# Three-layer modulated transformer and conformer network over 256 tokens

A Trainium2 kernel in Tile, and a series of changes to it. Each change is traced through the code, then its result is given.

The kernel runs six stages over a resident `x` of 256 tokens by 1024 features: two attention and SwiGLU pairs, then a conformer convolution module and a convolutional feed-forward. Projection weights arrive by `nc.sync.dma_start` into `raw` tiles and are split into high and low F32R pieces, and `mm3` sums three TensorE products per block in PSUM. Attention blocks are Python generators that `step` and `advance` weave between the projections, and `project` then reads the attention output `O`. Modulation rows after the first two are formed in the background by `bg_step`, stored to the DRAM tile `scratch` and fetched as `coef` tiles. Tile orders the engines through the reads and writes of each tile and through the slots of each tag, with `bufs` setting how many tiles of a tag may be live.

## The inputs

The reference program's inputs, by name, type and shape:

~~~text
x: float32 [1, 256, 1024]
c: float32 [1, 1024]
rel_bias: float32 [32, 8]
ada_w: float32 [2, 1024, 6144]
ada_b: float32 [2, 6144]
norm_g: float32 [2, 4, 1024]
moba_w_qkv: float32 [1, 1024, 3072]
moba_w_o: float32 [1, 1024, 1024]
diff_w_qkv: float32 [1, 1024, 3072]
diff_w_o: float32 [1, 1024, 1024]
diff_lambda: float32 [1, 4, 64]
diff_subln_g: float32 [1, 128]
ffn_w_in: float32 [2, 1024, 5632]
ffn_w_out: float32 [2, 2816, 1024]
c_2: float32 [1, 1024]
mod_w_2: float32 [1, 1024, 6144]
mod_b_2: float32 [1, 6144]
norm_pre_mix_2: float32 [1, 1024]
norm_post_mix_2: float32 [1, 1024]
norm_pre_ffn_2: float32 [1, 1024]
norm_post_ffn_2: float32 [1, 1024]
a_pw1_w_2: float32 [1, 1024, 2048]
a_pw1_b_2: float32 [1, 2048]
a_dw_w_2: float32 [1, 31, 1024]
a_dw_b_2: float32 [1, 1024]
a_ln_g_2: float32 [1, 1024]
a_ln_b_2: float32 [1, 1024]
a_pw2_w_2: float32 [1, 1024, 1024]
a_pw2_b_2: float32 [1, 1024]
b_group_w_2: float32 [0, 4, 256, 256]
b_group_b_2: float32 [0, 1024]
b_scale_2: float32 [0, 1024]
c_in_w_2: float32 [0, 1024, 3072]
c_conv_w_2: float32 [0, 3, 1024]
c_out_w_2: float32 [0, 1024, 1024]
f_up_w_2: float32 [1, 1024, 5632]
f_dw_w_2: float32 [1, 3, 5632]
f_dw_b_2: float32 [1, 5632]
f_down_w_2: float32 [1, 2816, 1024]
~~~

## The kernel

This version passes the check below.

~~~python
import math
from contextlib import ExitStack
import numpy as np
import concourse.bass as bass
import concourse.tile as tile
from concourse import mybir
from concourse.masks import make_identity
from concourse._compat import with_exitstack
F32 = mybir.dt.float32
F32R = mybir.dt.float32r
AF = mybir.ActivationFunctionType
ALU = mybir.AluOpType
PSUM = bass.MemoryType.PSUM
DRAM = bass.MemoryType.DRAM
P = 128
S = 256
D = 1024
NH = 8
DH = 128
FF = 2816
NK = D // P
EPS = 1e-6
LN_EPS = 1e-5
CW = 31
N_BUCKETS = 32
MAX_DISTANCE = 2048
BIG = 1e30
DVE_TILES = 2
PE_TILES = tuple(range(DVE_TILES, D // P))
UW = S + CW
def bucket_rows():
    exact = N_BUCKETS // 2
    rel = np.maximum(255 - np.arange(384), 0)
    nf = np.maximum(rel, 1).astype(np.float32)
    large = exact + (np.log(nf / np.float32(exact)) / np.float32(math.log(MAX_DISTANCE / exact))
                     * np.float32(N_BUCKETS - exact)).astype(np.int32)
    large = np.minimum(large, N_BUCKETS - 1)
    b = np.where(rel < exact, rel, large)
    return (b[None, :] == np.arange(N_BUCKETS)[:, None]).astype(np.float32)
@with_exitstack
def net(ctx: ExitStack, tc: tile.TileContext, a, out):
    nc = tc.nc
    def pool(name, bufs, **kw):
        return ctx.enter_context(tc.tile_pool(name=name, bufs=bufs, **kw))
    one = pool("one", 1)
    rawp = pool("rawp", 4)
    hlp = pool("hlp", 8)
    coef = pool("coef", 3)
    two = pool("two", 2)
    work = pool("work", 10)
    small = pool("small", 4)
    big = pool("big", 1)
    acc = pool("acc", 4, space=PSUM)
    up = pool("up", 2, space=PSUM)
    tr = pool("tr", 2, space=PSUM)
    dram = pool("dram", 1, space=DRAM)
    spare = ["v", "oh", "ol"]
    def load(parts):
        if spare:
            raw = big.tile([P, 2048], F32, name="raw0", tag=spare.pop())
        else:
            raw = rawp.tile([P, 2048], F32, name="raw")
        for dst, src in parts(raw):
            nc.sync.dma_start(dst, src)
        return raw
    def parked(*tags):
        rooms = []
        for tag in tags:
            if tag == "q":
                for _ in range(2):
                    t = two.tile([P, 1024], F32R, name="park", tag=tag)
                    rooms.append(t)
            else:
                t = big.tile([P, 2, 1024], F32R, name="park", tag=tag)
                rooms += [t[:, 0, :], t[:, 1, :]]
        return rooms
    def split(raw, blocks=False, rooms=None):
        pieces = []
        for j in range(2):
            r = raw[:, 1024 * j:1024 * j + 1024]
            if rooms:
                h, l = rooms[2 * j], rooms[2 * j + 1]
            else:
                h = hlp.tile([P, 1024], F32R, name="h")
                l = hlp.tile([P, 1024], F32R, name="l")
            if blocks:
                r = raw.rearrange("p (k n) -> p k n", k=8)[:, :, j * P:j * P + P]
                h, l = (t.rearrange("p (k n) -> p k n", k=8) for t in (h, l))
            nc.scalar.activation(h, r, AF.Copy)
            for k in (slice(0, 4), slice(4, 8)) if blocks else (slice(0, 512), slice(512, 1024)):
                nc.vector.tensor_sub(l[:, k], r[:, k], h[:, k].bitcast(F32))
            pieces.append((h, l))
        return pieces
    def rows_unit(w, k0, c0, rooms=None):
        return split(load(lambda raw: [(
            raw.rearrange("p (k n) -> p k n", k=2),
            w[k0 * P:k0 * P + 256, c0:c0 + 1024].rearrange("(k p) n -> p k n", p=P))]), rooms=rooms)
    def cols_unit(w, cols):
        width = 256 // len(cols)
        def parts(raw):
            v = raw.rearrange("p (k n) -> p k n", k=8)
            return [(v[:, :, i * width:i * width + width],
                     w[:, c:c + width].rearrange("(k p) n -> p k n", p=P))
                    for i, c in enumerate(cols)]
        return split(load(parts), blocks=True)
    def half_unit(w, q, cols, rooms=None):
        def parts(raw):
            v = raw.rearrange("p (k n) -> p k n", k=4)
            return [(v[:, :, i * 256:i * 256 + 256],
                     w[512 * q:512 * q + 512, c:c + 256].rearrange("(k p) n -> p k n", p=P))
                    for i, c in enumerate(cols)]
        return [tuple(t.rearrange("p (k n) -> p k n", k=2) for t in hl) for hl in split(load(parts), rooms=rooms)]
    def mm3(ps, lh, ll, rh, rl, start, stop):
        nc.tensor.matmul(ps, lh, rh, start=start, stop=False, skip_group_check=True)
        nc.tensor.matmul(ps, lh, rl, start=False, stop=False, skip_group_check=True)
        nc.tensor.matmul(ps, ll, rh, start=False, stop=stop, skip_group_check=True)
    ident = one.tile([P, P], F32, name="ident")
    make_identity(nc, ident)
    ones32 = one.tile([P, 32], F32, name="ones32")
    nc.vector.memset(ones32, 1.0)
    mhalf = one.tile([P, 1], F32, name="mhalf")
    nc.gpsimd.memset(mhalf, -0.5)
    x = one.tile([P, 2, D], F32, name="x")
    def silu_vec(src, name):
        c = one.tile([P, 8], F32, name=name + "_v")
        nc.sync.dma_start(c, src.rearrange("(p k) -> p k", p=P))
        cs = one.tile([P, 8], F32, name=name + "_s")
        nc.scalar.activation(cs, c, AF.Silu)
        return cs
    c1 = silu_vec(a["c"][0], "c1")
    c2 = silu_vec(a["c_2"][0], "c2")
    def halves(t):
        return [t[:, 0:512], t[:, 512:1024]]
    def bcast(vec):
        return bass.AP(tensor=vec.tensor, offset=vec.offset, ap=[[0, P], [1, D]])
    def bcast_coef(vec):
        t = coef.tile([P, D], F32, name="coef")
        nc.sync.dma_start(t, bcast(vec))
        return t
    scratch = dram.tile([18, D], F32, name="scratch")
    bquad = one.tile([P, 256], F32, name="bquad")
    gquad = one.tile([P, 256], F32, name="gquad")
    for t in (bquad, gquad):
        nc.gpsimd.memset(t, 0.0)
    def load_quad(vec, t):
        nc.sync.dma_start(t.rearrange("(g r) n -> g r n", r=32)[:, 0, :], vec.rearrange("(g n) -> g n", g=4))
        return t
    def mod_load(w, j, r):
        return load(lambda raw: [(
            raw.rearrange("p (k n) -> p k n", k=2),
            w[:, j * D:j * D + D].rearrange("(p k) n -> p k n", k=8)[:, 2 * r:2 * r + 2, :])])
    def mod_sum(w, j, c, init=None):
        t = None
        for r in range(4):
            raw = mod_load(w, j, r)
            for kk in range(2):
                k = 2 * r + kk
                src = raw[:, 1024 * kk:1024 * kk + 1024]
                if k == 0:
                    t = one.tile([P, D], F32, name="gemv")
                if k == 0 and init is None:
                    nc.vector.tensor_scalar(t, src, c[:, 0:1], None, op0=ALU.mult)
                else:
                    nc.vector.scalar_tensor_tensor(t, src, c[:, k:k + 1], t if k else init, op0=ALU.mult, op1=ALU.add)
            yield t if r == 3 else None
    def mod_finish(ps, b, j, g, slot):
        bq = load_quad(b[j * D:j * D + D], bquad)
        row = work.tile([P, 256], F32, name="row", tag="w")
        nc.vector.tensor_add(row, ps, bq)
        if g is not None:
            gq = load_quad(g, gquad)
            if j % 3 == 1:
                nc.vector.scalar_tensor_tensor(row, row, 1.0, gq, op0=ALU.add, op1=ALU.mult)
            else:
                nc.vector.tensor_mul(row, row, gq)
        nc.sync.dma_start(scratch[slot].rearrange("(g n) -> g n", g=4),
                          row.rearrange("(g r) n -> g r n", r=32)[:, 0, :])
    jobs = []
    for layer in range(3):
        if layer < 2:
            w, b, c = a["ada_w"][layer], a["ada_b"][layer], c1
            gains = [a["norm_g"][layer, i] for i in range(4)]
        else:
            w, b, c = a["mod_w_2"][0], a["mod_b_2"][0], c2
            gains = [a[n][0] for n in ("norm_pre_mix_2", "norm_post_mix_2", "norm_pre_ffn_2", "norm_post_ffn_2")]
        g_of = {0: None, 1: gains[0], 2: gains[1], 3: None, 4: gains[2], 5: gains[3]}
        for j in (1, 0, 2, 4, 3, 5):
            jobs.append((w, b, j, g_of[j], layer * 6 + j, c))
    done = set()
    def background():
        for w, b, j, g, slot, c in jobs[2:]:
            for t in mod_sum(w, j, c):
                if t is not None:
                    ps = tr.tile([P, 512], F32, name="tr")
                    for q in range(4):
                        nc.tensor.matmul(ps[32 * q:32 * q + 32, 0:256], ones32, t[:, 256 * q:256 * q + 256],
                                         start=True, stop=True, tile_position=(0, 32 * q), skip_group_check=True)
                    mod_finish(ps[:, 0:256], b, j, g, slot)
                    done.add(slot)
                yield
    bg = background()
    plan = {"left": 0, "slots": 0}
    def bg_plan(steps, slots):
        plan.update(left=steps, slots=slots)
    def bg_step():
        if plan["slots"] <= 0:
            return
        n = -(-plan["left"] // plan["slots"])
        plan["slots"] -= 1
        plan["left"] -= n
        for _ in range(n):
            next(bg, None)
    def fetch(layer, j):
        slot = layer * 6 + j
        while slot not in done:
            next(bg)
        return bcast_coef(scratch[slot])
    def first_coefs():
        ones = two.tile([P, P], F32, name="ones", tag="kk")
        nc.vector.memset(ones, 1.0)
        banks = [[acc.tile([P, 512], F32, name="acc") for _ in range(2)] for _ in range(2)]
        rows = []
        for _ in range(2):
            r = two.tile([P, D], F32, name="brow", tag="q")
            nc.vector.memset(r, 0.0)
            rows.append(r)
        w, b, j, g, slot, c = jobs[0]
        for r in range(4):
            raw = mod_load(w, j, r)
            if r == 1:
                for i in range(2):
                    nc.sync.dma_start(rows[i][0:1, :], b[None, jobs[i][2] * D:jobs[i][2] * D + D])
            if r == 2:
                gain = bcast_coef(g)
            if r == 3:
                for h in range(2):
                    nc.sync.dma_start(x[:, h, :], a["x"][0, h * P:h * P + P, :])
            for kk in range(2):
                k = 2 * r + kk
                for n in range(2):
                    c0 = 1024 * kk + 512 * n
                    nc.tensor.matmul(banks[0][n], c[:, k:k + 1].to_broadcast([P, P]), raw[:, c0:c0 + 512],
                                     start=k == 0, stop=False)
        for n in range(2):
            nc.tensor.matmul(banks[0][n], ones, rows[0][:, 512 * n:512 * n + 512], start=False, stop=True)
        A = coef.tile([P, D], F32, name="coef")
        for n in range(2):
            sl = slice(512 * n, 512 * n + 512)
            nc.vector.scalar_tensor_tensor(A[:, sl], banks[0][n], 1.0, gain[:, sl], op0=ALU.add, op1=ALU.mult)
        w, b, j, g, slot, c = jobs[1]
        t = list(mod_sum(w, j, c, rows[1]))[-1]
        for n in range(2):
            nc.tensor.matmul(banks[1][n], ones, t[:, 512 * n:512 * n + 512], start=True, stop=True)
        return halves(A), banks[1]
    nb = big.tile([P, NH, S], F32, name="nb")
    def bias_tiles():
        tab = two.tile([N_BUCKETS, NH], F32, name="tab", tag="kk")
        nc.sync.dma_start(tab, a["rel_bias"])
        hot = two.tile([N_BUCKETS, 384], F32, name="hot", tag="kk")
        nc.sync.dma_start(hot, a["hot"])
        ps = tr.tile([P, 512], F32, name="tr")
        nc.tensor.matmul(ps[:NH, 0:384], tab, hot, start=True, stop=True)
        u = two.tile([NH, 384], F32, name="urow", tag="kk")
        nc.vector.tensor_scalar(u, ps[:NH, 0:384], -1.0, None, op0=ALU.mult)
        nc.vector.memset(u[:, 256:384], BIG)
        d = dram.tile([NH, 384], F32, name="biasrows")
        nc.sync.dma_start(d, u)
        flip = work.tile([P, P], F32, name="flip", tag="w")
        nc.sync.dma_start(flip, a["flip"])
        for i in range(NH // 2):
            t = two.tile([P, 2, S], F32, name="toep", tag="kk")
            nc.sync.dma_start(t, bass.AP(tensor=d.tensor, offset=d.offset + 768 * i, ap=[[1, P], [384, 2], [1, S]]))
            ps = tr.tile([P, 512], F32, name="tr")
            nc.tensor.matmul(ps, flip, t.rearrange("p h n -> p (h n)"), start=True, stop=True)
            nc.scalar.activation(nb[:, 2 * i:2 * i + 2, :].rearrange("p h n -> p (h n)"), ps, AF.Copy)
    lam_init = 0.8 - 0.6 * math.exp(-0.3 * 1)
    nlam = one.tile([P, 1], F32, name="nlam")
    def lam_col():
        v = a["diff_lambda"][0]
        t = two.tile([P, 4, 64], F32, name="lamv", tag="kk")
        nc.sync.dma_start(t, bass.AP(tensor=v.tensor, offset=v.offset, ap=[[0, P], [64, 4], [1, 64]]))
        e = small.tile([P, 2], F32, name="lame")
        j = two.tile([P, 64], F32, name="lamj", tag="kk")
        for i in range(2):
            nc.vector.scalar_tensor_tensor(j, t[:, 2 * i, :], 1.0, t[:, 2 * i + 1, :], op0=ALU.mult, op1=ALU.mult,
                                           accum_out=e[:, i:i + 1])
        ex = small.tile([P, 2], F32, name="lamx")
        nc.scalar.activation(ex, e, AF.Exp)
        df = small.tile([P, 1], F32, name="lamd")
        nc.vector.tensor_sub(df, ex[:, 1:2], ex[:, 0:1])
        nc.vector.tensor_scalar(nlam, df, -lam_init, None, op0=ALU.add)
    vcol = one.tile([P, 41], F32, name="vcol")
    fcol = one.tile([P, 4, 44], F32, name="fcol")
    dcol = one.tile([P, DVE_TILES, CW], F32, name="dcol")
    def columns():
        r1 = two.tile([41, P], F32, name="rowsa", tag="kk")
        at = 0
        for v, n in ((a["a_pw1_b_2"][0], 16), (a["a_dw_b_2"][0], 8), (a["a_ln_g_2"][0], 8),
                     (a["a_ln_b_2"][0], 8), (a["diff_subln_g"][0], 1)):
            nc.sync.dma_start(r1[at:at + n, :], v.rearrange("(k p) -> k p", p=P))
            at += n
        ps = tr.tile([P, 512], F32, name="tr")
        nc.tensor.transpose(ps[:, :41], r1, ident[:41, :41])
        nc.vector.tensor_copy(vcol, ps[:, :41])
        nc.vector.tensor_scalar(vcol[:, 40:41], vcol[:, 40:41], 1.0 - lam_init, None, op0=ALU.mult)
        for i in range(4):
            rf = two.tile([44, P], F32, name="rowsf", tag="kk")
            v = a["f_dw_b_2"][0] if i == 3 else a["f_dw_w_2"][0, i]
            nc.sync.dma_start(rf, v.rearrange("(k p) -> k p", p=P))
            ps = tr.tile([P, 512], F32, name="tr")
            nc.tensor.transpose(ps[:, :44], rf, ident[:44, :44])
            nc.vector.tensor_copy(fcol[:, i, :], ps[:, :44])
        rd = two.tile([CW, DVE_TILES * P], F32, name="rowsd", tag="kk")
        nc.sync.dma_start(rd, a["a_dw_w_2"][0, :, 0:DVE_TILES * P])
        ps = tr.tile([P, 512], F32, name="tr")
        for t in range(DVE_TILES):
            nc.tensor.transpose(ps[:, t * CW:t * CW + CW], rd[:, t * P:t * P + P], ident[:CW, :CW])
        nc.vector.tensor_copy(dcol.rearrange("p t k -> p (t k)"), ps[:, :DVE_TILES * CW])
    sel = one.tile([P, 32], F32, name="sel")
    taps = one.tile([P, 8, 32], F32, name="taps")
    conv_lhs = {}
    def conv_taps():
        w = a["a_dw_w_2"][0]
        for j in range(4):
            rows = slice(32 * j, 32 * j + 32)
            nc.vector.tensor_copy(sel[rows, :], ident[rows, rows])
        for i in range(2):
            r = work.tile([P, 4, 32], F32, name="tapr", tag="w")
            if i == 1:
                nc.vector.memset(r[96:128, 3, :], 0.0)
            for q in range(4):
                m = 4 * i + q
                n = min(4, CW - 4 * m)
                nc.sync.dma_start(r[32 * q:32 * q + 32, 0:n, :],
                                  bass.AP(tensor=w.tensor, offset=w.offset + 4 * m * D, ap=[[32, 32], [D, n], [1, 32]]))
            ps = tr.tile([P, 512], F32, name="tr")
            nc.tensor.transpose(ps[:, 0:P], r.rearrange("p j c -> p (j c)"), ident)
            nc.vector.tensor_copy(taps[:, 4 * i:4 * i + 4, :].rearrange("p m t -> p (m t)"), ps[:, 0:P])
    def conv_weights(ts):
        for t in ts:
            i = PE_TILES.index(t)
            if i < 4:
                if i % 2 == 0:
                    base = big.tile([P, 2, 8, 4, 32], F32, name="dwl", tag=("oh", "ol")[i // 2])
                d = base[:, i % 2]
            elif i == 4:
                d = one.tile([P, 8, 4, 32], F32, name="dwl4", tag="gemv")
            else:
                d = coef.tile([P, 8, 4, 32], F32, name="dwl5", tag="coef")
            for m in range(8):
                nc.vector.tensor_tensor(d[:, m], taps[:, m, 4 * t:4 * t + 4].unsqueeze(2).to_broadcast([P, 4, 32]),
                                        sel[:, None, :].to_broadcast([P, 4, 32]), op=ALU.mult)
            conv_lhs[t] = d
    b_pw1, b_dw, ln_g, ln_b, subg = (vcol[:, i:j] for i, j in ((0, 16), (16, 24), (24, 32), (32, 40), (40, 41)))
    def squares(ss, i, src):
        junk = one.tile([P, 512], mybir.dt.bfloat16, name="junk")
        nc.scalar.activation(junk, src, AF.Square, scale=1.0 / 32, accum_out=ss[:, i:i + 1])
    def rstd_of(ss):
        v = small.tile([P, 1], F32, name="var")
        nc.gpsimd.tensor_scalar(v, ss[:, 0:1], ss[:, 1:2], EPS, op0=ALU.add, op1=ALU.add)
        r = small.tile([P, 1], F32, name="rstd")
        nc.gpsimd.tensor_tensor(r, v, mhalf, op=ALU.pow)
        return r
    def scaled(src, by):
        ss = small.tile([P, 2], F32, name="ss")
        ts = []
        for n in range(2):
            squares(ss, n, src[n])
            t = two.tile([P, 512], F32, name="hn")
            nc.vector.tensor_mul(t, src[n], by[n])
            ts.append(t)
        return ts, rstd_of(ss)
    def residual(h, ys, gate):
        ts, r = scaled(ys, halves(gate))
        for n in range(2):
            sl = slice(512 * n, 512 * n + 512)
            nc.vector.scalar_tensor_tensor(x[:, h, sl], ts[n], r, x[:, h, sl], op0=ALU.mult, op1=ALU.add)
    def new_T(name):
        th = big.tile([P, NK, S], F32R, name=name + "h")
        tl = big.tile([P, NK, S], F32R, name=name + "l")
        return th, tl
    def norm_T(h, scale, shift, T):
        ts, r = scaled(halves(x[:, h, :]), scale)
        for n, t in enumerate(ts):
            nc.vector.scalar_tensor_tensor(t, t, r, shift[n], op0=ALU.mult, op1=ALU.add)
        for n, t in enumerate(ts):
            ps = tr.tile([P, 512], F32, name="tr")
            for q in range(4):
                nc.tensor.transpose(ps[:, q * P:q * P + P], t[:, q * P:q * P + P], ident)
            v = ps.rearrange("p (k n) -> p k n", k=4)
            dst = [u[:, 4 * n:4 * n + 4, h * P:h * P + P] for u in T]
            nc.scalar.activation(dst[0], v, AF.Copy)
            nc.vector.tensor_sub(dst[1], v, dst[0].bitcast(F32))
    def tok(T, k, h):
        return [t[:, k, h * P:h * P + P] for t in T]
    def rows_matmul(ps, T, unit, k0, h, nk, ns=(0, 1)):
        last = k0 + 2 == nk
        order = [(i, n) for n in ns for i in range(2)] if last else [(i, n) for i in range(2) for n in ns]
        for i, n in order:
            lh, ll = tok(T, k0 + i, h)
            wh, wl = unit[i]
            sl = slice(512 * n, 512 * n + 512)
            mm3(ps[n], lh, ll, wh[:, sl], wl[:, sl], k0 + i == 0, k0 + i == nk - 1)
    def project(T, w, c0, tags=(), between=None, early=0):
        ps = [[acc.tile([P, 512], F32, name="acc") for _ in range(2)] for _ in range(2)]
        units = []
        for u in range(4):
            units.append(rows_unit(w, 2 * u, c0, parked(*tags) if u == 0 else None))
            bg_step()
            if u == 3:
                for e in range(early):
                    rows_matmul(ps[1], T, units[e], 2 * e, 1, NK)
                    between(3 + e)
            rows_matmul(ps[0], T, units[u], 2 * u, 0, NK)
            if between and u < 3:
                between(u)
        yield 0, ps[0]
        for n in range(2):
            for u in range(early, 4):
                rows_matmul(ps[1], T, units[u], 2 * u, 1, NK, (n,))
        yield 1, ps[1]
    def cols_matmul(ps, T, unit, between=None):
        for b, (wh, wl) in enumerate(unit):
            for k in range(NK):
                mm3(ps[:, b, :], wh[:, k, :], wl[:, k, :], T[0][:, k, :], T[1][:, k, :], k == 0, k == NK - 1)
            if between:
                between()
    def lead(T, w, cols, count):
        units, tiles = [], []
        def half(j, h):
            ps = up.tile([P, 512], F32, name="up")
            for i, (wh, wl) in enumerate(units[j]):
                for kk in range(2):
                    k = 2 * i + kk
                    lh, ll = tok(T, k, h)
                    mm3(ps, lh, ll, wh[:, kk, :], wl[:, kk, :], k == 0, k == NK - 1)
            nc.scalar.activation(tiles[j][:, h, :], ps, AF.Copy)
        for j in range(count):
            units.append([pc for q in range(2) for pc in half_unit(
                w, q, [c + 256 * j for c in cols], parked("v", "nb") if j == q == 0 else None)])
            t = two.tile([P, 2, 512], F32, name="led", tag="q")
            tiles.append(t)
            half(j, 0)
        for j in range(count):
            half(j, 1)
            for b in range(2):
                ps = tr.tile([P, 512], F32, name="tr")
                for i in range(2):
                    for h in range(2):
                        c0 = 256 * i + 128 * b
                        nc.tensor.transpose(ps[:, 256 * i + 128 * h:256 * i + 128 * h + 128],
                                            tiles[j][:, h, c0:c0 + 128], ident)
                yield ps.rearrange("p (b n) -> p b n", b=2)
    def col_blocks(T, w, cols, n, count=2):
        yield from lead(T, w, cols, count)
        for t in range(2 * count, n):
            ps = up.tile([P, 512], F32, name="up")
            pv = ps.rearrange("p (b n) -> p b n", b=2)
            cols_matmul(pv, T, cols_unit(w, [c + t * P for c in cols]))
            yield pv
    def block(diff, h, blk, q, kk, v, T):
        nk = P * (blk + 1)
        qs = slice(blk * P, blk * P + P)
        vs = slice(h * DH, h * DH + DH)
        nc2 = 2 if diff else 1
        ps = up.tile([P, 512], F32, name="up")
        mn = small.tile([P, 2], F32, name="mn")
        sm = small.tile([P, 2], F32, name="sm")
        e = []
        for c in range(nc2):
            sc = slice(c * nk, c * nk + nk)
            nc.tensor.matmul(ps[:, sc], q[:, c, qs] if diff else q[:, qs], kk[:, 0:nk], start=True, stop=True)
        for c in range(nc2):
            sc = slice(c * nk, c * nk + nk)
            s = work.tile([P, nk], F32, name="sc", tag="w")
            nc.vector.tensor_tensor_reduce(out=s, in0=ps[:, sc], in1=nb[:, h, S - nk:], scale=1.0, scalar=3.0e38,
                                           op0=ALU.add, op1=ALU.min, accum_out=mn[:, c:c + 1])
            nc.scalar.activation(s, s, AF.Exp, bias=mn[:, c:c + 1], scale=-1.0, accum_out=sm[:, c:c + 1])
            e.append(s)
        r = small.tile([P, 2], F32, name="rs")
        nc.vector.reciprocal(r[:, 0:nc2], sm[:, 0:nc2])
        if diff:
            rl = small.tile([P, 1], F32, name="rl")
            nc.vector.tensor_mul(rl, r[:, 1:2], nlam)
            nc.vector.tensor_scalar(e[1], e[1], rl, None, op0=ALU.mult)
            nc.vector.scalar_tensor_tensor(e[0], e[0], r[:, 0:1], e[1], op0=ALU.mult, op1=ALU.add)
        else:
            nc.vector.tensor_scalar(e[0], e[0], r[:, 0:1], None, op0=ALU.mult)
        yield
        pt = tr.tile([P, 512], F32, name="tr")
        for i in range(blk + 1):
            nc.tensor.transpose(pt[:, i * P:i * P + P], e[0][:, i * P:i * P + P], ident)
        et = work.tile([P, nk], F32, name="et", tag="w")
        nc.scalar.activation(et, pt[:, 0:nk], AF.Copy)
        po = up.tile([P, 512], F32, name="up")
        for i in range(blk + 1):
            lr = (v[:, i, vs], et[:, i * P:i * P + P])
            nc.tensor.matmul(po[:, 0:P], *(lr[::-1] if diff else lr), start=i == 0, stop=i == blk)
        if not diff:
            nc.scalar.activation(T[0][:, h, qs], po[:, 0:P], AF.Copy)
            nc.vector.tensor_sub(T[1][:, h, qs], po[:, 0:P], T[0][:, h, qs].bitcast(F32))
            return
        ss = small.tile([P, 1], F32, name="oss")
        junk = one.tile([P, 512], mybir.dt.bfloat16, name="junk")
        nc.scalar.activation(junk[:, 0:128], po[:, 0:P], AF.Square, accum_out=ss)
        var = small.tile([P, 1], F32, name="ovar")
        nc.gpsimd.tensor_scalar(var, ss, 1.0 / DH, EPS, op0=ALU.mult, op1=ALU.add)
        r = small.tile([P, 1], F32, name="orstd")
        nc.gpsimd.tensor_tensor(r, var, mhalf, op=ALU.pow)
        o = work.tile([P, P], F32, name="on", tag="w")
        nc.vector.tensor_scalar(o, po[:, 0:P], r, None, op0=ALU.mult)
        yield
        pn = tr.tile([P, 512], F32, name="tr")
        nc.tensor.transpose(pn[:, 0:P], o, ident)
        nc.scalar.activation(T[0][:, h, qs], pn[:, 0:P], AF.Identity, scale=subg)
        nc.vector.scalar_tensor_tensor(T[1][:, h, qs], pn[:, 0:P], subg, T[0][:, h, qs].bitcast(F32),
                                       op0=ALU.mult, op1=ALU.subtract)
    def attention(diff, T, w_qkv, w_o, first):
        v = big.tile([P, 2, D], F32, name="v")
        for h, ps in project(T, w_qkv, 2 * D, () if first else ("oh", "ol")):
            for n in range(2):
                nc.scalar.activation(v[:, h, 512 * n:512 * n + 512], ps[n], AF.Copy)
        O = new_T("o")
        pairs = []
        flight, waiting = [], []
        def advance(new=None):
            if new is not None:
                flight.append(new)
            for g in flight[::-1] if new is None else [new] + flight[-2::-1]:
                if next(g, flight) is flight:
                    flight.remove(g)
        def heads(i):
            q, kk = pairs[i]
            for blk in range(2):
                for hh in range(2):
                    waiting.append(lambda hh=hh, blk=blk: block(diff, 2 * i + hh, blk, q[:, hh], kk[:, hh], v, O))
        def step():
            if waiting:
                advance(waiting.pop(0)())
            elif flight:
                advance()
        for i in range(4):
            pq = acc.tile([P, 512], F32, name="acc")
            cols_matmul(pq.rearrange("p (b n) -> p b n", b=2), T, cols_unit(w_qkv, [256 * i]), step)
            bg_step()
            pv = pq.rearrange("p (b n) -> p b n", b=2)
            if diff:
                q = two.tile([P, 2, 2, S], F32, name="q")
                nc.gpsimd.memset(q[64:128, :, 0, :], 0.0)
                nc.gpsimd.memset(q[0:64, :, 1, :], 0.0)
                for cc in range(2):
                    rows = slice(64 * cc, 64 * cc + 64)
                    nc.scalar.activation(q[rows, :, cc, :], pv[rows], AF.Copy, scale=-64.0 ** -0.5)
            else:
                q = two.tile([P, 2, S], F32, name="q")
                nc.scalar.activation(q, pv, AF.Copy, scale=-float(DH) ** -0.5)
            pk = acc.tile([P, 512], F32, name="acc")
            cols_matmul(pk.rearrange("p (b n) -> p b n", b=2), T, cols_unit(w_qkv, [D + 256 * i]), step)
            bg_step()
            kk = two.tile([P, 2, S], F32, name="kk")
            nc.scalar.activation(kk, pk.rearrange("p (b n) -> p b n", b=2), AF.Copy)
            pairs.append((q, kk))
            heads(i)
        step()
        def between(u):
            step()
            while u == 3 and (waiting or flight):
                step()
        yield from project(O, w_o, 0, (), between, 1)
    def swiglu(T, w_in, w_out, hooks):
        NCH = FF // 256
        LAG = 2
        ups, hid, downs = {}, {}, {}
        banks = [[acc.tile([P, 512], F32, name="acc") for _ in range(2)] for _ in range(2)]
        def up_load(j):
            ups[j] = [pc for q in range(2) for pc in half_unit(w_in, q, [256 * j, FF + 256 * j],
                                                               parked("v", "q") if j == q == 0 else None)]
        def up_half(j, h):
            ps = up.tile([P, 512], F32, name="up")
            for i, (wh, wl) in enumerate(ups[j]):
                for kk in range(2):
                    k = 2 * i + kk
                    lh, ll = tok(T, k, h)
                    mm3(ps, lh, ll, wh[:, kk, :], wl[:, kk, :], k == 0, k == NK - 1)
            g = work.tile([P, 256], F32, name="sg", tag="w")
            nc.scalar.activation(g, ps[:, 0:256], AF.Silu)
            m = work.tile([P, 256], F32, name="m", tag="w")
            nc.vector.tensor_mul(m, g, ps[:, 256:512])
            hid[j, h] = m
        def turn(j, h):
            m = hid.pop((j, h))
            ps = tr.tile([P, 512], F32, name="tr")
            for i in range(2):
                nc.tensor.transpose(ps[:, i * P:i * P + P], m[:, i * P:i * P + P], ident)
            mh = work.tile([P, 2, P], F32R, name="mh", tag="w")
            ml = work.tile([P, 2, P], F32R, name="ml", tag="w")
            v = ps[:, 0:256].rearrange("p (b n) -> p b n", b=2)
            nc.scalar.activation(mh, v, AF.Copy)
            nc.vector.tensor_sub(ml, v, mh.bitcast(F32))
            hid[j, h] = (mh, ml)
        def down_half(j, h, ns=(0, 1)):
            mh, ml = hid[j, h]
            for n in ns:
                sl = slice(512 * n, 512 * n + 512)
                for b, (wh, wl) in enumerate(downs[j]):
                    mm3(banks[h][n], mh[:, b, :], ml[:, b, :], wh[:, sl], wl[:, sl],
                        j == 0 and b == 0, j == NCH - 1 and b == 1)
        for j in range(LAG):
            up_load(j)
            up_half(j, 0)
        for j in range(LAG):
            up_half(j, 1)
            turn(j, 0)
            turn(j, 1)
        late = []
        for j in range(LAG, NCH + LAG):
            if j < NCH:
                up_load(j)
                up_half(j, 0)
                up_half(j, 1)
                bg_step()
                if j in hooks:
                    hooks[j]()
            d = j - LAG
            downs[d] = rows_unit(w_out, 2 * d, 0)
            down_half(d, 0)
            if d < NCH - 3:
                down_half(d, 1)
            else:
                late.append(d)
            if j < NCH:
                turn(j, 0)
                turn(j, 1)
            bg_step()
        yield 0, banks[0]
        for n in range(2):
            for d in late:
                down_half(d, 1, (n,))
        yield 1, banks[1]
    def conformer(T, w1, w2, b2):
        lw = conv_lhs
        ud = dram.tile([D, UW], F32, name="ud")
        us = {}
        z = None
        for t, pv in enumerate(col_blocks(T, w1, [0, D], NK)):
            if t == 0:
                z = big.tile([P, NK, S], F32, name="z", tag="nb")
            if t == 4:
                conv_weights(PE_TILES[4:])
            sg = work.tile([P, S], F32, name="sg", tag="w")
            nc.scalar.activation(sg, pv[:, 1, :], AF.Sigmoid, bias=b_pw1[:, 8 + t:9 + t])
            if t in PE_TILES:
                u = two.tile([P, UW], F32, name="up", tag="kk")
            else:
                if not us:
                    ub = big.tile([P, DVE_TILES, UW], F32, name="ud", tag="v")
                u = us[t] = ub[:, t, :]
            nc.gpsimd.memset(u[:, 0:CW - 1], 0.0)
            nc.gpsimd.memset(u[:, S + CW - 1:], 0.0)
            nc.vector.scalar_tensor_tensor(u[:, CW - 1:S + CW - 1], pv[:, 0, :], b_pw1[:, t:t + 1], sg,
                                           op0=ALU.add, op1=ALU.mult)
            if t in PE_TILES:
                nc.sync.dma_start(ud[t * P:t * P + P, :], u)
        def conv_dve(ts):
            for t in ts:
                nc.scalar.activation(z[:, t, :], us[t][:, 0:S], AF.Identity, scale=dcol[:, t, 0:1],
                                     bias=b_dw[:, t:t + 1])
            for i in range(1, CW):
                for t in ts:
                    nc.vector.scalar_tensor_tensor(z[:, t, :], us[t][:, i:i + S], dcol[:, t, i:i + 1], z[:, t, :],
                                                   op0=ALU.mult, op1=ALU.add)
        ends = {}
        def conv_pe(t, h):
            ur = hlp.tile([P, 4, P + 28], F32, name="ur", tag="hl"[t % 2])
            for j in range(4):
                src = ud[t * P:t * P + P, h * P + j:]
                nc.sync.dma_start(ur[32 * j:32 * j + 32], bass.AP(tensor=ud.tensor, offset=src.offset,
                                                                ap=[[UW, 32], [32 * UW, 4], [1, P + 28]]))
            ps = acc.tile([P, 512], F32, name="acc")
            for m in range(8):
                for g in range(4):
                    mm = nc.tensor.matmul(ps[32 * g:32 * g + 32, 0:P], lw[t][:, m, g, :], ur[:, g, 4 * m:4 * m + P],
                                          start=m == 0, stop=m == 7, tile_position=(0, 32 * g), skip_group_check=True)
            ends[t, h] = mm.ins
            nc.scalar.activation(z[:, t, h * P:h * P + P], ps[:, 0:P], AF.Identity, bias=b_dw[:, t:t + 1])
        G = new_T("t")
        def ln_stats(h):
            hs = slice(h * P, h * P + P)
            pss = []
            st = small.tile([P, 2, 6], F32, name="bst")
            for n in range(2):
                ps = tr.tile([P, 512], F32, name="tr")
                for q in range(4):
                    with tc.issue_after(ends[max(PE_TILES[0], min(PE_TILES[-1], 4 * n + q + 2)), h]):
                        nc.tensor.transpose(ps[:, q * P:q * P + P], z[:, 4 * n + q, hs], ident)
                nc.vector.bn_stats(st[:, n, :], ps)
                pss.append(ps)
            mv = small.tile([P, 2], F32, name="bmv")
            nc.vector.bn_aggr(mv, st)
            var = small.tile([P, 1], F32, name="var")
            nc.gpsimd.tensor_scalar(var, mv[:, 1:2], LN_EPS, None, op0=ALU.add)
            r = small.tile([P, 1], F32, name="rstd")
            nc.gpsimd.tensor_tensor(r, var, mhalf, op=ALU.pow)
            ts = []
            for n in range(2):
                t = two.tile([P, 512], F32, name="hn")
                nc.vector.tensor_scalar(t, pss[n], mv[:, 0:1], r, op0=ALU.subtract, op1=ALU.mult)
                ts.append(t)
            return ts
        def ln_apply(h, ts):
            hs = slice(h * P, h * P + P)
            for n, t in enumerate(ts):
                ps = up.tile([P, 512], F32, name="up")
                sv = two.tile([P, 4, P], F32, name="sv", tag="kk")
                for q in range(4):
                    nc.tensor.transpose(ps[:, q * P:q * P + P], t[:, q * P:q * P + P], ident)
                for q in range(4):
                    k = 4 * n + q
                    nc.scalar.activation(sv[:, q, :], ps[:, q * P:q * P + P], AF.Silu, scale=ln_g[:, k:k + 1],
                                         bias=ln_b[:, k:k + 1])
                dst = [g[:, 4 * n:4 * n + 4, hs] for g in G]
                nc.scalar.activation(dst[0], sv, AF.Copy)
                nc.vector.tensor_sub(dst[1], sv, dst[0].bitcast(F32))
        conv_dve(range(DVE_TILES))
        for t in PE_TILES:
            conv_pe(t, 0)
        ts = ln_stats(0)
        for t in PE_TILES[:3]:
            conv_pe(t, 1)
        ln_apply(0, ts)
        for t in PE_TILES[3:]:
            conv_pe(t, 1)
        ts = ln_stats(1)
        def between(u):
            if u == 1:
                ln_apply(1, ts)
        bb = two.tile([P, D], F32, name="bb", tag="q")
        nc.sync.dma_start(bb, bcast(b2))
        for h, ps in project(G, w2, 0, (), between):
            ys = []
            for n in range(2):
                y = two.tile([P, 512], F32, name="y", tag="kk")
                nc.vector.tensor_add(y, ps[n], bb[:, 512 * n:512 * n + 512])
                ys.append(y)
            yield h, ys
    def conv_ffn(T, w_up, w_down):
        NT = FF // P
        banks = [[acc.tile([P, 512], F32, name="acc") for _ in range(2)] for _ in range(2)]
        hid, downs = {}, {}
        blocks = col_blocks(T, w_up, [0, FF], NT)
        def up_tile(t):
            pv = next(blocks)
            zz = two.tile([P, 2, S], F32, name="zz", tag="q")
            for b in range(2):
                f = b * 22 + t
                nc.scalar.activation(zz[:, b, :], pv[:, b, :], AF.Identity, scale=fcol[:, 2, f:f + 1],
                                     bias=fcol[:, 3, f:f + 1])
                for i in range(2):
                    lag = 2 - i
                    nc.vector.scalar_tensor_tensor(zz[:, b, lag:], pv[:, b, 0:S - lag], fcol[:, i, f:f + 1],
                                                   zz[:, b, lag:], op0=ALU.mult, op1=ALU.add)
            g = work.tile([P, 256], F32, name="sg", tag="w")
            nc.scalar.activation(g, zz[:, 0, :], AF.Silu)
            m = work.tile([P, 256], F32, name="m", tag="w")
            nc.vector.tensor_mul(m, g, zz[:, 1, :])
            mh = work.tile([P, S], F32R, name="mh", tag="w")
            ml = work.tile([P, S], F32R, name="ml", tag="w")
            nc.scalar.activation(mh, m, AF.Copy)
            nc.vector.tensor_sub(ml, m, mh.bitcast(F32))
            hid[t] = (mh, ml)
        def down_half(t, h, ns=(0, 1)):
            mh, ml = (m[:, h * P:h * P + P] for m in hid[t])
            wh, wl = downs[t // 2][t % 2]
            for n in ns:
                sl = slice(512 * n, 512 * n + 512)
                mm3(banks[h][n], mh, ml, wh[:, sl], wl[:, sl], t == 0, t == NT - 1)
        late = []
        LAG = 2
        for t in range(NT + LAG):
            if t < NT:
                up_tile(t)
                bg_step()
            d = t - LAG
            if d >= 0:
                if d % 2 == 0:
                    downs[d // 2] = rows_unit(w_down, d, 0)
                down_half(d, 0)
                if d < NT - 4:
                    down_half(d, 1)
                else:
                    late.append(d)
        yield 0, banks[0]
        for n in range(2):
            for d in late:
                down_half(d, 1, (n,))
        yield 1, banks[1]
    first = first_coefs()
    T = new_T("t")
    for h in range(2):
        norm_T(h, first[0], first[1], T)
    bias_tiles()
    lam_col()
    hooks = ({4: columns, 6: conv_taps}, {5: lambda: conv_weights(PE_TILES[0:2]), 7: lambda: conv_weights(PE_TILES[2:4])})
    stages = []
    for layer in range(2):
        w_qkv, w_o = ((a["moba_w_qkv"][0], a["moba_w_o"][0]), (a["diff_w_qkv"][0], a["diff_w_o"][0]))[layer]
        stages.append((layer, 2, lambda T, l=layer, q=w_qkv, o=w_o: attention(l == 1, T, q, o, l == 0)))
        stages.append((layer, 5, lambda T, l=layer: swiglu(T, a["ffn_w_in"][l], a["ffn_w_out"][l], hooks[l])))
    stages.append((2, 2, lambda T: conformer(T, a["a_pw1_w_2"][0], a["a_pw2_w_2"][0], a["a_pw2_b_2"][0])))
    stages.append((2, 5, lambda T: conv_ffn(T, a["f_up_w_2"][0], a["f_down_w_2"][0])))
    plans = ((12, 12), (20, 20), (4, 12), (24, 20), (0, 0), (4, 8))
    for i, (layer, gate, run) in enumerate(stages):
        bg_plan(*plans[i])
        for h, ys in run(T):
            if h == 0:
                g = fetch(layer, gate)
                if i + 1 < len(stages):
                    l2, j2 = (layer, 3) if gate == 2 else (layer + 1, 0)
                    scale, shift = halves(fetch(l2, j2 + 1)), halves(fetch(l2, j2))
                    T = new_T("o" if i == 4 else "t")
            residual(h, ys, g)
            if i + 1 < len(stages):
                norm_T(h, scale, shift, T)
            else:
                for n in range(2):
                    sl = slice(512 * n, 512 * n + 512)
                    nc.sync.dma_start(out[0, h * P:h * P + P, sl], x[:, h, sl])
_INS = ["x", "c", "rel_bias", "ada_w", "ada_b", "norm_g", "moba_w_qkv", "moba_w_o", "diff_w_qkv", "diff_w_o",
        "diff_lambda", "diff_subln_g", "ffn_w_in", "ffn_w_out", "c_2", "mod_w_2", "mod_b_2", "norm_pre_mix_2",
        "norm_post_mix_2", "norm_pre_ffn_2", "norm_post_ffn_2", "a_pw1_w_2", "a_pw1_b_2", "a_dw_w_2", "a_dw_b_2",
        "a_ln_g_2", "a_ln_b_2", "a_pw2_w_2", "a_pw2_b_2", "f_up_w_2", "f_dw_w_2", "f_dw_b_2", "f_down_w_2"]
def kernel(**inputs):
    import concourse.bacc as _bacc
    from concourse.bass_utils import run_bass_kernel_spmd as _run
    nc = _bacc.Bacc("TRN2", target_bir_lowering=False, num_devices=1)
    arrays, aps = {}, {}
    host = {n: np.ascontiguousarray(inputs[n]) for n in _INS}
    host["hot"] = bucket_rows()
    host["flip"] = np.ascontiguousarray(np.eye(P, dtype=np.float32)[::-1])
    for n, v in host.items():
        arrays[f"in_{n}_dram"] = v
        aps[n] = nc.dram_tensor(f"in_{n}_dram", v.shape, mybir.dt.from_np(v.dtype), kind="ExternalInput").ap()
    out = nc.dram_tensor("out_0_dram", (1, S, D), F32, kind="ExternalOutput").ap()
    with tile.TileContext(nc) as tc:
        net(tc, aps, out)
    r = _run(nc, [arrays], core_ids=[0])
    return r.results[0]["out_0_dram"]
~~~

## The check

Each version is built for the chip and then run in the instruction-level simulator with its race detector on. The run must end, and the outputs must be finite and agree with the reference within bounds. A version can fail by a data race (a PSUM bank conflict among them), a semaphore race, a deadlock, NaN or inf, wrong values, a read of memory that it has not written, or a refusal by the build. The simulator fills memory that was never written with NaN and refuses most reads of bytes that still belong to an earlier tile. Tile gives a tile its slot at its first write; tiles of one tag take their slots in the order in which the code first writes them, while other ready work may be reordered; a deadlock over slots is found when the kernel is built.

## Change 1, to the kernel above

~~~diff
--- before.py
+++ after.py
@@ -215,43 +215,59 @@
         while slot not in done:
             next(bg)
         return bcast_coef(scratch[slot])
-    def first_coefs():
+    def first_coefs(T):
         ones = two.tile([P, P], F32, name="ones", tag="kk")
         nc.vector.memset(ones, 1.0)
-        banks = [[acc.tile([P, 512], F32, name="acc") for _ in range(2)] for _ in range(2)]
-        rows = []
-        for _ in range(2):
-            r = two.tile([P, D], F32, name="brow", tag="q")
-            nc.vector.memset(r, 0.0)
-            rows.append(r)
-        w, b, j, g, slot, c = jobs[0]
-        for r in range(4):
-            raw = mod_load(w, j, r)
+        rows = [two.tile([1, D], F32, name="brow", tag="q") for _ in range(2)]
+        grow = two.tile([1, D], F32, name="grow", tag="kk")
+        def spread(row, k, start=True, stop=True, ps=None):
+            ps = ps or [acc.tile([P, 512], F32, name="acc") for _ in range(2)]
+            for n in range(2):
+                nc.tensor.matmul(ps[n], ones[0:k, :], row[:, 512 * n:512 * n + 512], start=start, stop=stop)
+            return ps
+        def sums(i):
+            w, b, j, g, slot, c = jobs[i]
+            t = (one, coef)[i].tile([P, D], F32, name="first", tag=("gemv", "coef")[i])
+            for r in range(4):
+                raw = load(lambda raw: [(
+                    raw[:, 1024 * kk:1024 * kk + 1024],
+                    w[:, j * D:j * D + D].rearrange("(p k) n -> p k n", k=8)[:, 2 * r + kk, :]) for kk in range(2)])
+                if i == r == 0:
+                    for m in range(2):
+                        nc.sync.dma_start(rows[m], b[None, jobs[m][2] * D:jobs[m][2] * D + D])
+                    nc.sync.dma_start(grow, g[None, :])
+                if i == 0 and r == 2:
+                    for h in range(2):
+                        nc.sync.dma_start(x[:, h, :], a["x"][0, h * P:h * P + P, :])
+                for kk in range(2):
+                    k = 2 * r + kk
+                    for n in range(2) if r == 3 else range(1):
+                        sl = slice(512 * n, 512 * n + 512) if r == 3 else slice(0, 1024)
+                        src = raw[:, 1024 * kk:1024 * kk + 1024][:, sl]
+                        if k == 0:
+                            nc.vector.tensor_scalar(t, src, c[:, 0:1], None, op0=ALU.mult)
+                        else:
+                            nc.vector.scalar_tensor_tensor(t[:, sl], src, c[:, k:k + 1], t[:, sl], op0=ALU.mult, op1=ALU.add)
+                yield t
+        gps = spread(grow, 1)
+        gain = coef.tile([P, D], F32, name="coef")
+        for n in range(2):
+            nc.scalar.activation(gain[:, 512 * n:512 * n + 512], gps[n], AF.Copy)
+        aps = spread(rows[0], 1, True, False)
+        t = list(sums(0))[-1]
+        spread(t, P, False, True, aps)
+        A = coef.tile([P, D], F32, name="coef")
+        for r, t in enumerate(sums(1)):
+            if r == 0:
+                for n in range(2):
+                    sl = slice(512 * n, 512 * n + 512)
+                    nc.vector.scalar_tensor_tensor(A[:, sl], aps[n], 1.0, gain[:, sl], op0=ALU.add, op1=ALU.mult)
+                sps = spread(rows[1], 1, True, False)
             if r == 1:
-                for i in range(2):
-                    nc.sync.dma_start(rows[i][0:1, :], b[None, jobs[i][2] * D:jobs[i][2] * D + D])
-            if r == 2:
-                gain = bcast_coef(g)
-            if r == 3:
-                for h in range(2):
-                    nc.sync.dma_start(x[:, h, :], a["x"][0, h * P:h * P + P, :])
-            for kk in range(2):
-                k = 2 * r + kk
-                for n in range(2):
-                    c0 = 1024 * kk + 512 * n
-                    nc.tensor.matmul(banks[0][n], c[:, k:k + 1].to_broadcast([P, P]), raw[:, c0:c0 + 512],
-                                     start=k == 0, stop=False)
-        for n in range(2):
-            nc.tensor.matmul(banks[0][n], ones, rows[0][:, 512 * n:512 * n + 512], start=False, stop=True)
-        A = coef.tile([P, D], F32, name="coef")
-        for n in range(2):
-            sl = slice(512 * n, 512 * n + 512)
-            nc.vector.scalar_tensor_tensor(A[:, sl], banks[0][n], 1.0, gain[:, sl], op0=ALU.add, op1=ALU.mult)
-        w, b, j, g, slot, c = jobs[1]
-        t = list(mod_sum(w, j, c, rows[1]))[-1]
-        for n in range(2):
-            nc.tensor.matmul(banks[1][n], ones, t[:, 512 * n:512 * n + 512], start=True, stop=True)
-        return halves(A), banks[1]
+                part = scaled(halves(x[:, 0, :]), halves(A))
+        spread(t, P, False, True, sps)
+        for h in range(2):
+            norm_T(h, halves(A), sps, T, None if h else part)
     nb = big.tile([P, NH, S], F32, name="nb")
     def bias_tiles():
         tab = two.tile([N_BUCKETS, NH], F32, name="tab", tag="kk")
@@ -379,8 +395,8 @@
         th = big.tile([P, NK, S], F32R, name=name + "h")
         tl = big.tile([P, NK, S], F32R, name=name + "l")
         return th, tl
-    def norm_T(h, scale, shift, T):
-        ts, r = scaled(halves(x[:, h, :]), scale)
+    def norm_T(h, scale, shift, T, part=None):
+        ts, r = part or scaled(halves(x[:, h, :]), scale)
         for n, t in enumerate(ts):
             nc.vector.scalar_tensor_tensor(t, t, r, shift[n], op0=ALU.mult, op1=ALU.add)
         for n, t in enumerate(ts):
@@ -517,7 +533,7 @@
                                        op0=ALU.mult, op1=ALU.subtract)
     def attention(diff, T, w_qkv, w_o, first):
         v = big.tile([P, 2, D], F32, name="v")
-        for h, ps in project(T, w_qkv, 2 * D, () if first else ("oh", "ol")):
+        for h, ps in project(T, w_qkv, 2 * D, ("oh", "ol")):
             for n in range(2):
                 nc.scalar.activation(v[:, h, 512 * n:512 * n + 512], ps[n], AF.Copy)
         O = new_T("o")
@@ -794,10 +810,8 @@
             for d in late:
                 down_half(d, 1, (n,))
         yield 1, banks[1]
-    first = first_coefs()
     T = new_T("t")
-    for h in range(2):
-        norm_T(h, first[0], first[1], T)
+    first_coefs(T)
     bias_tiles()
     lam_col()
     hooks = ({4: columns, 6: conv_taps}, {5: lambda: conv_weights(PE_TILES[0:2]), 7: lambda: conv_weights(PE_TILES[2:4])})
~~~

The change rewrites first_coefs(T) to form both first coefficient sums on VectorE, to add the bias and gain rows through one-row matmuls in spread, to run norm_T itself, and to park "oh" and "ol" in both attention layers. Two things are to be checked: whether the three coef slots serve gain, first and A in write order, and whether every spread of grow and rows follows the dma_start that fills it.

`coef = pool("coef", 3)` gives three slots. Three tiles take that tag here: `gain`, first written by the ScalarE copies from `gps`; the `t` of `sums(1)`, first written by `tensor_scalar` at `k == 0`; and `A`, first written in the loop body at `r == 0`, after that `t` has been yielded. The `t` of `sums(0)` lies in `one` under "gemv". Three tiles meet three slots in the order gain, t, A, and none waits.

`sums` contains `yield t`, so a call runs nothing until it is iterated. `nc.sync.dma_start(grow, g[None, :])` is therefore issued inside `t = list(sums(0))[-1]`. `gps = spread(grow, 1)` stands above that line, and its two matmuls read both halves of `grow` with no earlier write. The DMA that follows is ordered behind them as a write after a read.

`aps = spread(rows[0], 1, True, False)` has the same fault but is written after the `grow` matmuls. `rows[1]` is read only in the loop over `sums(1)`, after its DMA. The gain matmuls read bytes that nothing has written.

Verdict: it reads memory that it has not written, or goes out of bounds.

Result: the version read memory that it had not written, or went out of bounds.

~~~text
RuntimeError: Attempt to read data for sbuf tensor grow_126 (id: 28) accessed memory that's uninitialized
~~~

## Change 2, to the kernel above

~~~diff
--- before.py
+++ after.py
@@ -216,41 +216,43 @@
             next(bg)
         return bcast_coef(scratch[slot])
     def first_coefs():
-        ones = two.tile([P, P], F32, name="ones", tag="kk")
+        ones = one.tile([1, P], F32, name="ones")
         nc.vector.memset(ones, 1.0)
         banks = [[acc.tile([P, 512], F32, name="acc") for _ in range(2)] for _ in range(2)]
-        rows = []
-        for _ in range(2):
-            r = two.tile([P, D], F32, name="brow", tag="q")
-            nc.vector.memset(r, 0.0)
-            rows.append(r)
-        w, b, j, g, slot, c = jobs[0]
-        for r in range(4):
-            raw = mod_load(w, j, r)
-            if r == 1:
-                for i in range(2):
-                    nc.sync.dma_start(rows[i][0:1, :], b[None, jobs[i][2] * D:jobs[i][2] * D + D])
-            if r == 2:
-                gain = bcast_coef(g)
-            if r == 3:
-                for h in range(2):
-                    nc.sync.dma_start(x[:, h, :], a["x"][0, h * P:h * P + P, :])
-            for kk in range(2):
-                k = 2 * r + kk
-                for n in range(2):
-                    c0 = 1024 * kk + 512 * n
-                    nc.tensor.matmul(banks[0][n], c[:, k:k + 1].to_broadcast([P, P]), raw[:, c0:c0 + 512],
-                                     start=k == 0, stop=False)
-        for n in range(2):
-            nc.tensor.matmul(banks[0][n], ones, rows[0][:, 512 * n:512 * n + 512], start=False, stop=True)
+        gains = [up.tile([P, 512], F32, name="up") for _ in range(2)]
+        rows = [two.tile([1, D], F32, name="brow", tag="q") for _ in range(2)]
+        grow = two.tile([1, D], F32, name="grow", tag="kk")
+        def spread(ps, row, stop):
+            for n in range(2):
+                nc.tensor.matmul(ps[n], ones, row[:, 512 * n:512 * n + 512], start=True, stop=stop)
+        def products(i):
+            w, b, j, g, slot, c = jobs[i]
+            for r in range(4):
+                raw = mod_load(w, j, r)
+                if i == r == 0:
+                    for m in range(2):
+                        nc.sync.dma_start(rows[m], b[None, jobs[m][2] * D:jobs[m][2] * D + D])
+                    nc.sync.dma_start(grow, g[None, :])
+                if r == 0:
+                    spread(banks[i], rows[i], False)
+                if i == 0 and r == 3:
+                    for h in range(2):
+                        nc.sync.dma_start(x[:, h, :], a["x"][0, h * P:h * P + P, :])
+                for kk in range(2):
+                    k = 2 * r + kk
+                    for n in range(2):
+                        c0 = 1024 * kk + 512 * n
+                        nc.tensor.matmul(banks[i][n], c[:, k:k + 1].to_broadcast([P, P]), raw[:, c0:c0 + 512],
+                                         start=False, stop=k == 7)
+        products(0)
+        spread(gains, grow, True)
+        gain = coef.tile([P, D], F32, name="coef")
         A = coef.tile([P, D], F32, name="coef")
         for n in range(2):
             sl = slice(512 * n, 512 * n + 512)
+            nc.scalar.activation(gain[:, sl], gains[n], AF.Copy)
             nc.vector.scalar_tensor_tensor(A[:, sl], banks[0][n], 1.0, gain[:, sl], op0=ALU.add, op1=ALU.mult)
-        w, b, j, g, slot, c = jobs[1]
-        t = list(mod_sum(w, j, c, rows[1]))[-1]
-        for n in range(2):
-            nc.tensor.matmul(banks[1][n], ones, t[:, 512 * n:512 * n + 512], start=True, stop=True)
+        products(1)
         return halves(A), banks[1]
     nb = big.tile([P, NH, S], F32, name="nb")
     def bias_tiles():
@@ -517,7 +519,7 @@
                                        op0=ALU.mult, op1=ALU.subtract)
     def attention(diff, T, w_qkv, w_o, first):
         v = big.tile([P, 2, D], F32, name="v")
-        for h, ps in project(T, w_qkv, 2 * D, () if first else ("oh", "ol")):
+        for h, ps in project(T, w_qkv, 2 * D, ("oh", "ol")):
             for n in range(2):
                 nc.scalar.activation(v[:, h, 512 * n:512 * n + 512], ps[n], AF.Copy)
         O = new_T("o")
@@ -555,18 +557,17 @@
                 q = two.tile([P, 2, S], F32, name="q")
                 nc.scalar.activation(q, pv, AF.Copy, scale=-float(DH) ** -0.5)
             pk = acc.tile([P, 512], F32, name="acc")
-            cols_matmul(pk.rearrange("p (b n) -> p b n", b=2), T, cols_unit(w_qkv, [D + 256 * i]), step)
+            cols_matmul(pk.rearrange("p (b n) -> p b n", b=2), T, cols_unit(w_qkv, [D + 256 * i]))
             bg_step()
             kk = two.tile([P, 2, S], F32, name="kk")
             nc.scalar.activation(kk, pk.rearrange("p (b n) -> p b n", b=2), AF.Copy)
             pairs.append((q, kk))
-            heads(i)
-        step()
-        def between(u):
-            step()
-            while u == 3 and (waiting or flight):
-                step()
-        yield from project(O, w_o, 0, (), between, 1)
+            if i:
+                heads(i - 1)
+        heads(3)
+        while flight:
+            advance()
+        yield from project(O, w_o, 0)
     def swiglu(T, w_in, w_out, hooks):
         NCH = FF // 256
         LAG = 2
~~~

The change forms both first coefficient rows on TensorE, starting each chain with a one-row bias matmul, and in attention drops step from the key projection, queues heads one pair late and ends with an advance loop. Two things are to be checked: whether every block that heads puts in waiting runs before project reads O, and whether q and kk slots lose their last readers before a later pair's first write.

Each `heads` call queues four blocks, sixteen in all. Only the query projection passes `step`, which gives two steps per pair. `heads(0)` is called at the end of `i == 1`, so the steps of `i == 0` and `i == 1` find `waiting` empty. Those of `i == 2` and `i == 3` start two blocks each: heads 0 and 1, both token halves. `while flight:` then calls `advance()` with no argument, which finishes blocks in flight and pops nothing from `waiting`. Twelve blocks, heads 2 to 7, never run.

`project(O, w_o, 0)` reads heads 0 and 1 at `u == 0`. At `u == 1`, `tok(T, 2, 0)` reads `O` at head 2, which nothing wrote. Those bytes of slot "oh" still belong to the weight pieces that the value projection parked through `("oh", "ol")`.

For the "q" and "kk" slots, pair 2 can take those of pair 1 and need not wait for pair 0's readers. The last two are written at `i == 3`, but read no tile of a later pair, so they can run first. Pair 1 has no readers. The slots turn over; the output projection would multiply leftover weights.

Verdict: it reads memory that it has not written, or goes out of bounds.

Result: the version read memory that it had not written, or went out of bounds.

~~~text
RuntimeError: Attempt to read data for sbuf tensor oh_479 (id: 91) accessed memory that's potentially conflicting with
  - park_305 (line 74, id: 67)
~~~

## Change 3, to the kernel above

~~~diff
--- before.py
+++ after.py
@@ -560,13 +560,12 @@
             kk = two.tile([P, 2, S], F32, name="kk")
             nc.scalar.activation(kk, pk.rearrange("p (b n) -> p b n", b=2), AF.Copy)
             pairs.append((q, kk))
-            heads(i)
-        step()
-        def between(u):
-            step()
-            while u == 3 and (waiting or flight):
-                step()
-        yield from project(O, w_o, 0, (), between, 1)
+            if i:
+                heads(i - 1)
+        heads(3)
+        while flight:
+            advance()
+        yield from project(O, w_o, 0)
     def swiglu(T, w_in, w_out, hooks):
         NCH = FF // 256
         LAG = 2
@@ -598,11 +597,11 @@
             nc.scalar.activation(mh, v, AF.Copy)
             nc.vector.tensor_sub(ml, v, mh.bitcast(F32))
             hid[j, h] = (mh, ml)
-        def down_half(j, h, ns=(0, 1)):
-            mh, ml = hid[j, h]
-            for n in ns:
-                sl = slice(512 * n, 512 * n + 512)
-                for b, (wh, wl) in enumerate(downs[j]):
+        def down_half(j, h):
+            mh, ml = hid.pop((j, h))
+            for b, (wh, wl) in enumerate(downs[j]):
+                for n in range(2):
+                    sl = slice(512 * n, 512 * n + 512)
                     mm3(banks[h][n], mh[:, b, :], ml[:, b, :], wh[:, sl], wl[:, sl],
                         j == 0 and b == 0, j == NCH - 1 and b == 1)
         for j in range(LAG):
@@ -633,9 +632,8 @@
                 turn(j, 1)
             bg_step()
         yield 0, banks[0]
-        for n in range(2):
-            for d in late:
-                down_half(d, 1, (n,))
+        for d in late:
+            down_half(d, 1)
         yield 1, banks[1]
     def conformer(T, w1, w2, b2):
         lw = conv_lhs
~~~

The change queues attention's heads one pair late, ends with an advance loop before a plain project, and makes swiglu's down_half pop hid and loop over both column halves per weight block. Two things are to be checked: whether q and kk slots lose their last readers before a later pair's first write, and whether every block that heads puts in waiting runs before project reads O.

Tags "q" and "kk" have two slots each. At `i == 2` the new `q` waits for pair 0's. The blocks of pair 0 with `blk == 0` start in the query projection and those with `blk == 1` in the key projection, after that write in code order. They read no tile of a later pair, so they do not wait for the new tile and can run ahead of it. Pair 3 can take the slots of pair 2, whose tiles no block that starts reads. These slots turn over.

`heads(0)` is first called at the end of `i == 1`, so eight steps find nothing. The four steps of `i == 2` start pair 0's blocks and the four of `i == 3` start pair 1's. Then `heads(2)` and `heads(3)` leave eight blocks in `waiting`. `while flight:` calls `advance()`, which finishes started blocks and never pops `waiting`, so heads 4 to 7 are never written.

At `u == 2`, `project(O, w_o, 0)` reads `tok(T, 4, 0)`. In the first layer the previous tenant of "oh" is `raw0`, placed there when `load` popped `spare`. The read meets bytes still belonging to that tile, and a chip would multiply old weights.

Verdict: it reads memory that it has not written, or goes out of bounds.

Result: the version read memory that it had not written, or went out of bounds.

~~~text
RuntimeError: Attempt to read data for sbuf tensor oh_469 (id: 93) accessed memory that's potentially conflicting with
  - raw0_136 (line 60, id: 27)
~~~
